# A change to a kernel

A Trainium2 kernel in Tile for eight cores. Each change is traced through the code before it is run; then its result is given, and at the end why.

## The inputs

From the reference program:

~~~python
D_MODEL = 1024
BATCH = 1
SEQ = 512
DEPTH = 2
CHUNK = 64
N_MEM = 256
HEAD_DIM = 64
A_HEADS = 6
A_WIDTH = A_HEADS * HEAD_DIM
A_DECAY_LORA = 32
A_ICLR_LORA = 32
A_VRES_LORA = 32
A_GATE_LORA = 64
A_GN_EPS = 64e-5
A_PROJ = 3 * A_WIDTH + A_DECAY_LORA + A_ICLR_LORA + A_GATE_LORA
B_HEADS = 6
B_WIDTH = B_HEADS * HEAD_DIM
B_PREV_CHUNKS = 8
B_BAND = (B_PREV_CHUNKS + 1) * CHUNK
REL_MAX = 256
N_REL = CHUNK - 1 + REL_MAX + 1
C_GROUPS = 4
C_GROUP_DIM = 64
C_WIDTH = C_GROUPS * C_GROUP_DIM
POOL_WINDOWS = (2, 4, 8, 16)
MIX_WIDTH = A_WIDTH + B_WIDTH + C_WIDTH
IN_PROJ = A_PROJ + 3 * B_WIDTH + C_WIDTH
X_HEADS = 4
X_HEAD_DIM = D_MODEL // X_HEADS
D_FF = 2816
RMS_EPS = 1e-6
NEG_INF = -1e30
kernel_name = "hybrid_rwkv7_chunkattn_pool_macaron"
~~~

The reference program's inputs, by name, type and shape, before any split over the cores:

~~~text
x: bfloat16 [1, 512, 1024]
mem: bfloat16 [1, 256, 1024]
norm_ffn1: bfloat16 [2, 1024]
ffn1_wi: bfloat16 [2, 1024, 5632]
ffn1_wo: bfloat16 [2, 2816, 1024]
norm_mix: bfloat16 [2, 1024]
w_in: bfloat16 [2, 1024, 2688]
w_out: bfloat16 [2, 1024, 1024]
a_mu: bfloat16 [2, 1280]
a_w0: bfloat16 [2, 384]
a_w_up: bfloat16 [2, 32, 384]
a_a0: bfloat16 [2, 384]
a_a_up: bfloat16 [2, 32, 384]
a_g_up: bfloat16 [2, 64, 384]
a_k_k: bfloat16 [2, 384]
a_k_a: bfloat16 [2, 384]
a_r_k: bfloat16 [2, 6, 64]
a_gn_g: bfloat16 [2, 384]
a_gn_b: bfloat16 [2, 384]
a_v0: bfloat16 [1, 384]
a_v_down: bfloat16 [1, 384, 32]
a_v_up: bfloat16 [1, 32, 384]
b_q_gain: bfloat16 [2, 64]
b_k_gain: bfloat16 [2, 64]
b_rel_bias: bfloat16 [2, 6, 320]
c_pool_w: bfloat16 [2, 4, 64, 64]
c_pool_scale: bfloat16 [2, 256]
norm_cross: bfloat16 [2, 1024]
norm_mem: bfloat16 [2, 1024]
x_wq: bfloat16 [2, 1024, 1024]
x_wkv: bfloat16 [2, 1024, 2048]
x_wo: bfloat16 [2, 1024, 1024]
x_q_gain: bfloat16 [2, 256]
x_k_gain: bfloat16 [2, 256]
norm_ffn2: bfloat16 [2, 1024]
ffn2_wi: bfloat16 [2, 1024, 5632]
ffn2_wo: bfloat16 [2, 2816, 1024]
~~~

## The kernel

This version passes the check below. Parts that the changes do not touch are left out, as marked.

~~~python
import numpy as np
import ml_dtypes
import concourse.bass as bass
from concourse import mybir
from concourse.kernels.custom_comms import mesh
BF = mybir.dt.bfloat16
H = mybir.dt.float16
FR = mybir.dt.float32r
F32 = mybir.dt.float32
I32 = mybir.dt.int32
ALU = mybir.AluOpType
ACT = mybir.ActivationFunctionType
AX = mybir.AxisListType.X
G8 = [list(range(8))]
W8 = ("core_a", "core_b", "hbm")
L, D, T, DFF = 2, 1024, 512, 2816
HT = 256
FS = DFF // 8
FJ = [(0, 128), (128, 128), (256, 96)]
EPS = 1e-6
GN_EPS = 64e-5
EM = float(np.exp(-0.5))
# ... lines 23 to 38 left out
    same = (p // 64) == (f // 64)
# ... lines 40 to 58 left out
def _bands():
    i = np.arange(128)
    p, f = i[:, None], i[None, :]
    out = np.zeros((2, 128, 6, 128), np.float32)
    for c, wins in enumerate(((2, 4), (8, 16))):
        for g, win in enumerate(wins):
            inw = (p <= f) & (p > f - win)
            cnt = np.minimum(f + 1, win).astype(np.float32)
            out[c, :, 3 * g + 0] = inw / cnt - (p == f)
            out[c, :, 3 * g + 1] = inw / float(win) - (p == f)
            out[c, :, 3 * g + 2] = ((p - 128) > (f - win)) / float(win)
    return out.reshape(2, 128, 768).astype(np.float16)
def _relsel():
    x = np.arange(640)
    idx = np.clip(511 - x, -63, 256) + 63
    j = np.zeros((384, 640), np.float32)
    j[idx, x] = 1.0
    return j.astype(ml_dtypes.bfloat16)
def kernel(tc, ins, outs):
    nc = tc.nc
    V, S, G, PE, SY = nc.vector, nc.scalar, nc.gpsimd, nc.tensor, nc.sync
    pid = nc.s_assert_within(SY.snap(SY.partition_id()), 0, 7, skip_runtime_bounds_check_because='core index is in 0..7')
    s6 = nc.s_assert_within(SY.snap((pid + 2) >> 3), 0, 1, skip_runtime_bounds_check_because='core index is in 0..7')
    s7 = nc.s_assert_within(SY.snap((pid + 1) >> 3), 0, 1, skip_runtime_bounds_check_because='core index is in 0..7')
    hd = nc.s_assert_within(SY.snap(pid - s6 - s7), 0, 5, skip_runtime_bounds_check_because='core index is in 0..7')
# ... lines 84 to 87 left out
    bdram = nc.inline_tensor(_bands(), name="k_bands")
# ... lines 89 to 96 left out
    erev = nc.dram_tensor("k_erev", [L, 640], BF)
    import contextlib
    es = contextlib.ExitStack()
    with es:
# ... lines 101 to 106 left out
        w1 = es.enter_context(tc.sbuf_pool(name="w1", bufs=1))
# ... lines 108 to 110 left out
        def P(shape, dt, tag):
            return cp.tile(shape, dt, name=tag, tag=tag)
        ONE = set("mvg mvT mvd mdv nhd fsg oxb oot xsq xpr nst nhf nhl xqT nsq mk2 mt1 mav mkr".split())
        def W(shape, dt, tag):
            return (w1 if tag in ONE else wk).tile(shape, dt, name=tag, tag=tag)
        def W3(shape, tag):
            return w3.tile(shape, FR, name=tag, tag=tag)
        def RX(shape, tag, dt=H):
            return rx.tile(shape, dt, name=tag, tag="rx")
        def W1(shape, tag, dt=H, name=None):
            return w1.tile(shape, dt, name=name or tag, tag=tag)
        def ps(pool, shape, dt=F32, tag="t"):
            return pool.tile(shape, dt, name=f"ps_{tag}", tag=tag)
        def acc():
            return ps(pacc, [128, 512], F32, "acc")
        def sm(shape=(128, 512), dt=F32):
            t = ps(psm, [128, 512] if dt == F32 else [128, 1024], dt, "sm" if dt == F32 else "sm")
            return t
        def rw():
            return ps(prw, [128, 512], F32, "rw")
        NF = cn.index("tot") + 1
        con = P([128, (len(cn) - NF) * 128], BF, "con")
        conl = RX([128, NF * 128], "conl", BF)
        SY.dma_start(out=conl[:], in_=cdram[:, 0:NF * 128])
        SY.dma_start(out=con[:], in_=cdram[:, NF * 128:])
        conr = P([128, NF * 128], FR, "conr")
        V.tensor_copy(out=conr[:], in_=conl[:])
        CR = {n: conr[:, i * 128:(i + 1) * 128] for i, n in enumerate(cn[:NF])}
        C = {n: con[:, i * 128:(i + 1) * 128] for i, n in enumerate(cn[NF:])}
        ident = C["identb"]
        ones = C["onesb"]
        identR = CR["ident"]
        ident32 = identR.bitcast(F32)
        onesR = CR["ones"]
        istackR = CR["istack"][:, 0:64]
        identH = P([128, 128], H, "identH")
        V.tensor_copy(out=identH[:], in_=ident)
        identH = identH[:]
        xin = RX([128, 4, 128], "xin", BF)
        SY.dma_start(out=xin[:], in_=ins["x"][0].rearrange("(i p) f -> p i f", p=128))
        grow = P([24, 128], BF, "grow")
        for n, nm in enumerate(("norm_ffn1", "norm_mix", "norm_cross", "norm_ffn2")):
            SY.dma_start(out=grow[2 * n:2 * n + 2, :], in_=ins[nm][:, :])
        SY.dma_start(out=grow[8:24, :], in_=ins["norm_mem"].rearrange("l (k p) -> (l k) p", p=128))
        seln = P([128, 2], F32, "seln")
        SY.dma_start(out=seln[:], in_=sdram[bass.ds(pid, 1), :, :].rearrange("o p c -> (o p) c"))
        lscale = P([128, 1], F32, "lscale")
        SY.dma_start(out=lscale[:], in_=ldram[:, :])
        wt = {}
        pend = []
        def wtile(key, shape):
            nm = key[0].replace("ffn1", "ffn").replace("ffn2", "ffn")
            pool, tag = (wp, nm) if nm in ("ffn_wi", "ffn_wo") else \
                (cp, nm)
            wt[key] = pool.tile(shape, BF, name="w_" + "_".join(map(str, key)), tag="w_" + tag)
            return wt[key]
        def q(fn):
            pend.append(fn)
        def dma(out, in_):
            return SY.dma_start(out=out, in_=in_)
        def load_wi(l, nm):
            t = wtile((nm + "_wi", l), [128, 8, 2 * FS])
            src = ins[nm + "_wi"][l].rearrange("(k p) f -> p k f", p=128)
            for k in range(0, 8, 4):
                for c in (0, 1):
                    q(lambda k=k, c=c: dma(t[:, k:k + 4, c * FS:(c + 1) * FS],
                                           src[:, k:k + 4, bass.ds(pid * FS + c * DFF, FS)]))
        def load_wo(l, nm):
            t = wtile((nm + "_wo", l), [128, 8, 3, 128])
            src = ins[nm + "_wo"][l].rearrange("(r h) c -> h r c", h=FS)
            for j, (o, n) in enumerate(FJ):
                q(lambda j=j, o=o, n=n: dma(t[0:n, :, j, :], src[o:o + n]))
        def load_mix(l):
            t = wtile(("win", l), [128, 8, 512])
            src = ins["w_in"][l].rearrange("(k p) f -> p k f", p=128)
            cols = [(0, 64 * pid, 64), (64, 64 * pid + 384, 64),
                    (128, vcol + 768, 64), (192, 1152, 128),
                    (320, 64 * pid + 1280, 64), (384, 64 * pid + 1664, 64),
                    (448, acol + 2048, 64)]
            for o, c, n in cols:
                if isinstance(c, int):
                    q(lambda o=o, c=c, n=n: dma(t[:, :, o:o + n], src[:, :, c:c + n]))
                else:
                    q(lambda o=o, c=c, n=n: dma(t[:, :, o:o + n], src[:, :, bass.ds(c, n)]))
        def load_wout(l):
            t = wtile(("wout", l), [128, 8, 128])
            s = ins["w_out"][l]
            q(lambda: dma(t[0:64, 0:6, :], s[0:384].rearrange("(h p) c -> p h c", p=64)))
            q(lambda: dma(t[64:128, 0:6, :], s[384:768].rearrange("(h p) c -> p h c", p=64)))
            q(lambda: dma(t[:, 6:8, :], s[768:1024].rearrange("(h p) c -> p h c", p=128)))
        def load_kv(l):
            t = wtile(("xk", l), [128, 8, 256])
            src = ins["x_wkv"][l].rearrange("(k p) f -> p k f", p=128)
            q(lambda: dma(t[:], src[:, :, bass.ds((pid >> 1) * 256, 256)]))
            t2 = wtile(("xv", l), [128, 8, 128])
            q(lambda: dma(t2[:], src[:, :, bass.ds(pid * 128 + 1024, 128)]))
            t3 = wtile(("xo", l), [128, 8, 128])
            q(lambda: dma(t3[:], ins["x_wo"][l].rearrange("(k p) c -> p k c", p=128)))
        def load_q(l):
            t = wtile(("xq", l), [128, 8, 256])
            q(lambda: dma(t[:], ins["x_wq"][l].rearrange("(k p) c -> p k c", p=128)))
        def pump(n, inst=None):
            for _ in range(min(n, len(pend))):
                d = pend.pop(0)()
                if inst is not None:
                    tc.add_manual_dep(d.ins, inst.ins.name,
                                      mybir.DependencyInfo(mybir.DependencyClass.Sync, mybir.DependencyReason.DATA),
                                      reason="pace")
        load_wi(0, "ffn1")
        pump(4)
        load_wo(0, "ffn1")
        pump(3)
        NV = 320 + 128 + 6 * 64 + 128
        rows, upb, bib, pwb, rels = {}, {}, {}, {}, {}
        for l in range(L):
            r = RX([1, NV + 128 + 512], f"row{l}", BF)
            rows[l] = r
            def rowload(o, n, src):
                SY.dma_start(out=r[0:1, o:o + n], in_=src)
            mu = ins["a_mu"][l:l + 1]
            rowload(0, 64, mu[:, bass.ds(64 * pid, 64)])
            rowload(64, 64, mu[:, bass.ds(64 * pid + 384, 64)])
            rowload(128, 64, mu[:, bass.ds(64 * pid + 768, 64)])
            rowload(192, 128, mu[:, 1152:1280])
            o = 320
            for nm in ("a_w0", "a_a0", "a_k_k", "a_k_a"):
                rowload(o, 64, ins[nm][l:l + 1, bass.ds(64 * hd, 64)])
                o += 64
            rowload(o, 64, ins["a_r_k"].rearrange("l h d -> l (h d)")[l:l + 1, bass.ds(64 * hd, 64)])
            o += 64
            for nm in ("a_gn_g", "a_gn_b"):
                rowload(o, 64, ins[nm][l:l + 1, bass.ds(64 * hd, 64)])
                o += 64
            rowload(o, 64, ins["a_v0"][0:1, bass.ds(64 * hd, 64)])
            o += 64
            rowload(o, 64, ins["b_q_gain"][l:l + 1, :])
            rowload(o + 64, 64, ins["b_k_gain"][l:l + 1, :])
            o += 128
            rowload(o, 128, ins["c_pool_scale"][l:l + 1, bass.ds(128 * s7, 128)])
            o += 128
            rowload(o, 256, ins["x_q_gain"][l:l + 1, :])
            rowload(o + 256, 256, ins["x_k_gain"][l:l + 1, :])
            u = P([128, 192], BF, f"upb{l}")
            V.memset(u[:], 0.0)
            SY.dma_start(out=u[0:32, 0:64], in_=ins["a_w_up"][l, :, bass.ds(64 * hd, 64)])
            SY.dma_start(out=u[32:64, 64:128], in_=ins["a_a_up"][l, :, bass.ds(64 * hd, 64)])
            SY.dma_start(out=u[64:128, 128:192], in_=ins["a_g_up"][l, :, bass.ds(64 * hd, 64)])
            upb[l] = u
            pw = P([128, 128], BF, f"pw{l}")
            V.memset(pw[:], 0.0)
            SY.dma_start(out=pw[0:64, 0:64],
                         in_=ins["c_pool_w"][l, bass.ds(2 * s7, 1)].rearrange("o c d -> (o c) d"))
            SY.dma_start(out=pw[64:128, 64:128],
                         in_=ins["c_pool_w"][l, bass.ds(2 * s7 + 1, 1)].rearrange("o c d -> (o c) d"))
            pwb[l] = pw
            rc = P([3, 128], BF, f"relc{l}")
            V.memset(rc[:], 0.0)
            rb = ins["b_rel_bias"][l, bass.ds(hd, 1), :]
            SY.dma_start(out=rc[0:2, :], in_=rb[:, 0:256].rearrange("o (k p) -> (o k) p", p=128))
            SY.dma_start(out=rc[2:3, 0:64], in_=rb[:, 256:320])
            rels[l] = rc
        vdn = P([64, 32], BF, "vdn")
        SY.dma_start(out=vdn[:], in_=ins["a_v_down"][0, bass.ds(64 * hd, 64), :])
        vup = P([32, 64], BF, "vup")
        SY.dma_start(out=vup[:], in_=ins["a_v_up"][0, :, bass.ds(64 * hd, 64)])
        bands = P([128, 768], H, "bands")
        q(lambda: dma(bands[:], bdram[bass.ds(s7, 1), :, :].rearrange("o p c -> (o p) c")))
        relj = RX([128, 3, 640], "relj", BF)
        dma(relj[:], rdram.rearrange("(k p) c -> p k c", p=128))
        memin = W1([128, 2, 1024], "B4", BF, "memin")
        q(lambda: dma(memin[:], ins["mem"][0].rearrange("(t p) f -> p t f", p=128)))
        load_mix(0)
        load_kv(0)
        load_wout(0)
        load_q(0)
        load_wi(0, "ffn2")
        load_wo(0, "ffn2")
        load_wi(1, "ffn1")
        load_kv(1)
        load_wo(1, "ffn1")
        load_mix(1)
        load_wout(1)
        load_q(1)
        load_wi(1, "ffn2")
        load_wo(1, "ffn2")
        gps = sm(dt=BF)
        PE.transpose(gps[:, 0:24], grow[0:24, :], ident[0:24, 0:24])
        gcol = P([128, 24], F32, "gcol")
        V.tensor_copy(out=gcol[:], in_=gps[:, 0:24])
        xr = [P([128, HT], F32, f"xr{h}") for h in range(2)]
        for h in range(2):
            xp = sm(dt=BF)
            for t in range(2):
                PE.transpose(xp[:, t * 128:(t + 1) * 128], xin[:, 2 * h + t, :], ident)
            V.tensor_copy(out=xr[h][:], in_=xp[:, 0:HT])
        meaner = P([8, 2], FR, "meaner")
        V.tensor_scalar(out=meaner[:], in0=onesR[0:8, 0:2].bitcast(F32), scalar1=1.0 / D, scalar2=None, op0=ALU.mult)
        isel = P([128, 128], BF, "isel")
        V.tensor_scalar(out=isel[:], in0=ident, scalar1=seln[:, 0:1], scalar2=None, op0=ALU.mult)
        vb = {}
        def prep_params(l):
            r = rows[l]
            NR = NV + 640
            t = W1([128, NR], "A4", BF, "vbt")
            tk = P([128, 704], BF, f"vb{l}")
            o = 0
            while o < NR:
                n = min(512, NR - o)
                p = sm()
                PE.matmul(p[:, 0:n], lhsT=ones[0:1, :], rhs=r[0:1, o:o + n], start=True, stop=True)
                S.copy(out=t[:, o:o + n], in_=p[:, 0:n])
                o += n
            V.tensor_copy(out=tk[:, 0:320], in_=t[:, 0:320])
            V.tensor_copy(out=tk[:, 320:704], in_=t[:, 448:832])
            d = {"mu": tk[:, 0:320]}
            V.tensor_scalar(out=tk[:, 128:192], in0=t[:, 128:192], scalar1=seln[:, 0:1], scalar2=None, op0=ALU.mult)
            o = 448
            for nm in ("kk", "ka", "rk", "gng", "gnb", "v0"):
                d[nm] = tk[:, o - 128:o - 64]
                o += 64
            gk = P([128, 64], F32, f"gk{l}")
            V.scalar_tensor_tensor(out=gk[:], in0=t[:, o:o + 64], scalar=8.0, in1=t[:, o + 64:o + 128],
                                   op0=ALU.mult, op1=ALU.mult)
            d["gk"] = gk
            o += 128
            pwh = P([128, 128], H, f"pwh{l}")
            V.scalar_tensor_tensor(out=pwh[:], in0=pwb[l][:], scalar=seln[:, 1:2], in1=t[:, o:o + 128],
                                   op0=ALU.mult, op1=ALU.mult)
            pwb[l] = pwh
            o += 128
            gx = P([128, 256], F32, f"gx{l}")
            V.scalar_tensor_tensor(out=gx[:], in0=t[:, o:o + 256], scalar=16.0, in1=t[:, o + 256:o + 512],
                                   op0=ALU.mult, op1=ALU.mult)
            d["gx"] = gx
            hk = P([128, 64], BF, f"hk{l}")
            V.tensor_scalar(out=hk[:], in0=d["ka"], scalar1=0.5, scalar2=None, op0=ALU.mult)
            ok = P([128, 64], F32, f"ok{l}")
            V.tensor_scalar(out=ok[:], in0=d["ka"], scalar1=-0.5, scalar2=1.0, op0=ALU.mult, op1=ALU.add)
            d["hk"], d["ok"] = hk, ok
            b = P([128, 192], BF, f"bib{l}")
            V.memset(b[:], 0.0)
            V.tensor_copy(out=b[0:1, 0:128], in_=r[0:1, 320:448])
            V.tensor_scalar(out=upb[l][64:128, 128:192], in0=upb[l][64:128, 128:192], scalar1=0.5, scalar2=None,
                            op0=ALU.mult)
            V.tensor_copy(out=b[64:128, 128:192], in_=upb[l][64:128, 128:192])
            bib[l] = b
            rp = sm(dt=BF)
            PE.transpose(rp[:, 0:3], rels[l][:], ident[0:3, 0:3])
            rT = W([128, 4], BF, "relT")
            V.tensor_copy(out=rT[:, 0:3], in_=rp[:, 0:3])
            ev = W1([1, 640], "pm0", BF, "erv")
            for o, n in ((0, 320), (320, 320)):
                p = sm()
                for k in range(3):
                    PE.matmul(p[0:1, 0:n], lhsT=rT[:, k:k + 1], rhs=relj[:, k, o:o + n],
                              start=(k == 0), stop=(k == 2))
                V.tensor_copy(out=ev[0:1, o:o + n], in_=p[0:1, 0:n])
            SY.dma_start(out=erev[l:l + 1, :], in_=ev[:])
            ms = P([128, 512], BF, f"mst{l}")
            e0 = erev[l:l + 1, 0:512]
            hank = bass.AP(e0.tensor, e0.offset, [[1, 128], [1, 512]])
            SY.dma_start(out=ms[:], in_=hank)
            V.memset(ms[64:128, 448:512], -1e30)
            d["mst"] = ms
            vb[l] = d
        def exchange(out, in_, pat="R p f -> S p R f", stream=None, rearrange=False):
            f = mesh.tile_mesh_alltoall_device if rearrange else mesh.tile_mesh_allgather_device
            f(tc, out, in_, pat, replica_groups=G8, stream=stream)
        def rsq(x, n, tag, np_=128):
            y = wk.tile([np_, n], F32, name="rsqy", tag="rsqy" + tag)
            V.tensor_scalar(out=y[:].bitcast(I32), in0=x.bitcast(I32), scalar1=-0.5, scalar2=1597463007.0,
                            op0=ALU.mult, op1=ALU.add)
            t = wk.tile([np_, n], F32, name="rsqt", tag="rsqt" + tag)
            for it in range(2):
                V.tensor_tensor(out=t[:], in0=y[:], in1=y[:], op=ALU.mult)
                V.scalar_tensor_tensor(out=t[:], in0=t[:], scalar=-0.5, in1=x, op0=ALU.mult, op1=ALU.mult)
                dst = x if it == 1 else y[:]
                V.scalar_tensor_tensor(out=dst, in0=t[:], scalar=1.5, in1=y[:], op0=ALU.add, op1=ALU.mult)
        def norm_send(h, gi, cross=False, lo=False):
            sq = W([128, HT], FR, "nsq")
            S.activation(out=sq[:], in_=xr[h][:], func=ACT.Square)
            p = sm()
            PE.matmul(p[0:1, 0:HT], lhsT=onesR[:, 0:1], rhs=sq[:], start=True, stop=True)
            st = W([1, HT], FR, "nst")
            V.tensor_copy(out=st[:], in_=p[0:1, 0:HT])
            st8 = W([8, HT], FR, "nst8")
            exchange(st8[:], st[:], "R p f -> S (R p) f", stream=f"n{h}")
            pc = sm()
            for t in range(2):
                PE.matmul(pc[:, 2 * t:2 * t + 2], lhsT=st8[:, t * 128:(t + 1) * 128], rhs=meaner[:], start=True, stop=True)
            xs = W([128, 2], F32, "nxs")
            V.tensor_scalar(out=xs[:], in0=pc[:, 0:4:2], scalar1=EPS, scalar2=None, op0=ALU.add)
            rsq(xs[:], 2, "n")
            dgt = W([128, 2, 128], FR, "ndg")
            for t in range(2):
                V.tensor_scalar(out=dgt[:, t, :], in0=ident, scalar1=xs[:, t:t + 1], scalar2=None, op0=ALU.mult)
            rs = sm()
            PE.matmul(rs[:, 0:HT], lhsT=onesR, rhs=dgt[:].rearrange("p a b -> p (a b)"), start=True, stop=True)
            hn = W([128, HT], H, "nhn")
            V.scalar_tensor_tensor(out=hn[:], in0=xr[h][:], scalar=gcol[:, gi:gi + 1], in1=rs[:, 0:HT],
                                   op0=ALU.mult, op1=ALU.mult)
            if cross:
                hd4 = W([128, 8, 128], H, "nhd")
                V.tensor_copy(out=hd4[:].rearrange("p (a b) f -> p a (b f)", a=4),
                              in_=hn[:].unsqueeze(1).to_broadcast([128, 4, HT]))
                ht = RX([128, 8, 128], "xht")
                exchange(ht[:], hd4[:], "R p S f -> S p R f", stream=f"s{h}", rearrange=True)
            else:
                ht = RX([128, 8, HT], "ht")
                exchange(ht[:], hn[:], stream=f"s{h}")
            if lo:
                hf = W([128, HT], F32, "nhf")
                V.scalar_tensor_tensor(out=hf[:], in0=xr[h][:], scalar=gcol[:, gi:gi + 1], in1=rs[:, 0:HT],
                                       op0=ALU.mult, op1=ALU.mult)
                hl = W([128, HT], H, "nhl")
                V.tensor_tensor(out=hl[:], in0=hf[:], in1=hn[:], op=ALU.subtract)
                htl = RX([128, 8, HT], "htl")
                exchange(htl[:], hl[:], stream=f"s{h}")
                return ht, htl
            return ht
        def ffn_in(l, nm, h, ht):
            w = wt[(nm + "_wi", l)]
            hid = [RX([128, 8, HT], f"hid{j}") for j in range(3)]
            for j, (o, n) in enumerate(FJ):
                pg = acc()
                pu = acc()
                for k in range(8):
                    PE.matmul(pg[0:n, 0:HT], lhsT=w[:, k, o:o + n], rhs=ht[:, k, :], start=(k == 0), stop=(k == 7))
                for k in range(8):
                    PE.matmul(pu[0:n, 0:HT], lhsT=w[:, k, FS + o:FS + o + n], rhs=ht[:, k, :],
                              start=(k == 0), stop=(k == 7))
                th = W([128, HT], F32, "fth")
                a = S.activation(out=th[0:n], in_=pg[0:n, 0:HT], func=ACT.Tanh, scale=0.5)
                sg = W([128, HT], F32, "fsg")
                V.scalar_tensor_tensor(out=sg[0:n], in0=th[0:n], scalar=1.0, in1=pg[0:n, 0:HT],
                                       op0=ALU.add, op1=ALU.mult)
                hh = W([128, HT], H, f"fhh{j}")
                V.scalar_tensor_tensor(out=hh[0:n], in0=sg[0:n], scalar=0.5, in1=pu[0:n, 0:HT],
                                       op0=ALU.mult, op1=ALU.mult)
                exchange(hid[j][0:n], hh[0:n, :], stream=f"h{j}")
                pump(1, a)
            return hid
        def ffn_out(l, nm, h, hid):
            w = wt[(nm + "_wo", l)]
            po = acc()
            i = 0
            for j, (o, n) in enumerate(FJ):
                for r in range(8):
                    PE.matmul(po[:, 0:HT], lhsT=w[0:n, r, j, :], rhs=hid[j][0:n, r, :],
                              start=(i == 0), stop=(i == 23))
                    i += 1
            a = V.scalar_tensor_tensor(out=xr[h][:], in0=po[:, 0:HT], scalar=0.5, in1=xr[h][:],
                                       op0=ALU.mult, op1=ALU.add)
            pump(1, a)
        mt = P([128, 8, 256], BF, "memT")
        memrs = P([128, 2], F32, "memrs")
        memek = P([128, 2], F32, "memek")
        membc = P([128, 256], F32, "membc")
        def mem_setup():
            scr = W1([128, 2, 1024], "A4", BF, "memh")
            for t in range(2):
                S.activation(out=scr[:, t, :], in_=memin[:, t, :], func=ACT.Square, accum_out=memrs[:, t:t + 1])
            V.tensor_scalar(out=memrs[:], in0=memrs[:], scalar1=1.0 / D, scalar2=EPS, op0=ALU.mult, op1=ALU.add)
            V.tensor_scalar(out=memek[:], in0=memrs[:], scalar1=256 * EPS, scalar2=None, op0=ALU.mult)
            rsq(memrs[:], 2, "n")
            dgt = W([128, 2, 128], FR, "ndg")
            for t in range(2):
                V.tensor_scalar(out=dgt[:, t, :], in0=ident, scalar1=memrs[:, t:t + 1], scalar2=None, op0=ALU.mult)
            rs = sm()
            PE.matmul(rs[:, 0:256], lhsT=onesR, rhs=dgt[:].rearrange("p a b -> p (a b)"), start=True, stop=True)
            V.tensor_copy(out=membc[:], in_=rs[:, 0:256])
            for t in range(2):
                p = sm(dt=BF)
                for k in range(8):
                    PE.transpose(p[:, k * 128:(k + 1) * 128], memin[:, t, k * 128:(k + 1) * 128], ident)
                S.copy(out=mt[:, :, t * 128:(t + 1) * 128], in_=p[:].rearrange("p (k m) -> p k m", k=8))
        def mem_layer(l):
            ml = [W1([128, 8, 256], "A4", BF, "ml"), W1([128, 8, 256], "B4", BF, "mll")]
            for k in range(8):
                gc = gcol[:, 8 + 8 * l + k:9 + 8 * l + k]
                V.tensor_scalar(out=ml[0][:, k, :], in0=mt[:, k, :], scalar1=gc, scalar2=None, op0=ALU.mult)
                V.scalar_tensor_tensor(out=ml[1][:, k, :], in0=mt[:, k, :], scalar=gc, in1=ml[0][:, k, :],
                                       op0=ALU.mult, op1=ALU.subtract)
            kf = W([128, 2, 256], FR, "mE")
            for t in range(2):
                p = acc()
                for k in range(16):
                    PE.matmul(p[:, 0:256], lhsT=ml[k // 8][:, k % 8, t * 128:(t + 1) * 128],
                              rhs=wt[("xk", l)][:, k % 8, :], start=(k == 0), stop=(k == 15))
                sc = W([128, 256], F32, "mbk")
                ss = W([128, 1], F32, "kss")
                S.activation(out=sc[:], in_=p[:, 0:256], func=ACT.Square, accum_out=ss[:])
                V.tensor_tensor(out=ss[:], in0=ss[:], in1=memek[:, t:t + 1], op=ALU.add)
                rsq(ss[:], 1, "1")
                V.scalar_tensor_tensor(out=kf[:, t, :], in0=p[:, 0:256], scalar=ss[:], in1=vb[l]["gx"][:],
                                       op0=ALU.mult, op1=ALU.mult)
            kT = P([128, 2, 256], FR, "kT")
            p = sm()
            for dt_ in range(2):
                for t in range(2):
                    o = dt_ * 256 + t * 128
                    PE.matmul(p[:, o:o + 128], lhsT=kf[:, t, dt_ * 128:(dt_ + 1) * 128], rhs=identR,
                              start=True, stop=True)
            V.tensor_copy(out=kT[:], in_=p[:, 0:512].rearrange("p (a b) -> p a b", a=2))
            p = acc()
            for k in range(16):
                PE.matmul(p[:, 0:256], lhsT=wt[("xv", l)][:, k % 8, :], rhs=ml[k // 8][:, k % 8, :],
                          start=(k == 0), stop=(k == 15))
            vt = w1.tile([128, 256], H, name="vt", tag="vt")
            V.tensor_tensor(out=vt[:], in0=p[:, 0:256], in1=membc[:], op=ALU.mult)
            va = W1([128, 8, 256], "A4", H, "va")
            exchange(va[:], vt[:], stream="mem")
            vp = P([128, 8, 128], H, "vp")
            for hh in range(4):
                p = acc()
                for t in range(2):
                    for dt_ in range(2):
                        PE.matmul(p[:, t * 128:(t + 1) * 128], lhsT=va[:, 2 * hh + dt_, t * 128:(t + 1) * 128],
                                  rhs=wt[("xo", l)][:, 2 * hh + dt_, :], start=(dt_ == 0), stop=(dt_ == 1))
                S.copy(out=vp[:, 2 * hh:2 * hh + 2, :], in_=p[:, 0:256].rearrange("p (a b) -> p a b", a=2))
            return kT, vp
# ... lines 532 to 586 left out
        def bc(ap, n):
            return ap.unsqueeze(1).to_broadcast([128, n, ap.shape[-1]])
        def mixer(l, h, ht, stt):
# ... lines 590 to 597 left out
            for t in range(2):
# ... lines 599 to 608 left out
                a = V.tensor_tensor(out=pm[:], in0=pp[:, 0:320], in1=d["mu"], op=ALU.mult)
# ... lines 610 to 622 left out
                qk.append(qkt)
                PE.matmul(pp[:, 0:320], lhsT=CR["shift"], rhs=pm[:], start=False, stop=(i == 0),
                          skip_group_check=True)
                if i > 0:
                    PE.matmul(pp[:, 0:320], lhsT=CR["carry"], rhs=stt["pm"][(i + 1) % 2][:], start=False, stop=True,
                              skip_group_check=True)
                S.copy(out=pr[:, t, :], in_=pp[:, 0:320])
            rr, kk_, vv = pr[:, :, 0:64], pr[:, :, 64:128], pr[:, :, 128:192]
            lp = sm()
            for t in range(2):
                PE.matmul(lp[:, t * 128:(t + 1) * 128], lhsT=pr[:, t, 192:320], rhs=identR, start=True, stop=True)
            lo = W([128, 256], H, "mlo")
            S.activation(out=lo[:], in_=lp[:, 0:256], func=ACT.Tanh, scale=lscale[:])
            V.tensor_copy(out=lo[32:64, :], in_=lp[32:64, 0:256])
            zz = sm()
            for t in range(2):
                o = t * 192
                PE.matmul(zz[:, o:o + 192], lhsT=lo[:, t * 128:(t + 1) * 128], rhs=upb[l][:], start=True, stop=False)
                PE.matmul(zz[:, o:o + 192], lhsT=ones, rhs=bib[l][:], start=False, stop=True)
            zv = zz[:, 0:384].rearrange("p (a b) -> p a b", a=2)
            tz = W([128, 2, 128], F32, "mtz")
            S.activation(out=tz[:], in_=zv[:, :, 0:128], func=ACT.Tanh, scale=0.5)
            gS = W([128, 2, 64], F32, "mgS")
            S.copy(out=gS[:], in_=zv[:, :, 128:192])
            if l == 0:
                V.tensor_copy(out=vfirst[h][:], in_=vv)
            else:
                vT = sm()
                for t in range(2):
# ... lines 652 to 657 left out
                vds = W([32, 256], H, "mvd")
                V.tensor_scalar(out=vds[:], in0=vd[0:32, 0:256], scalar1=seln[0:32, 0:1], scalar2=None, op0=ALU.mult)
                vda = RX([32, 8, 256], "mvda")
                exchange(vda[:], vds[:], stream=f"s{h}")
                vg = sm()
# ... lines 663 to 683 left out
            E = W([128, 2, 4, 64], F32, "mE")
# ... lines 685 to 710 left out
            X = W([128, 2, 128], FR, "mX")
# ... lines 712 to 719 left out
            for c in range(2):
                r0 = slice(64 * c, 64 * c + 64)
                for t in range(2):
                    V.tensor_tensor(out=bkb[r0, t, :, c, :], in0=bk[r0, t],
                                    in1=E[r0, t, 2, :].unsqueeze(1).to_broadcast([64, 2, 64]), op=ALU.mult)
            dg = W([128, 2, 2, 64], FR, "mdg")
            for t in range(2):
                V.tensor_tensor(out=dg[:, t], in0=ident.rearrange("p (a b) -> p a b", a=2),
                                in1=bc(E[:, t, 3, :], 2), op=ALU.mult)
            tT = []
# ... lines 730 to 737 left out
            NM = W1([128, 2, 2, 256], "A4" if h == 0 else "B4", FR, "mNM")
            Lp = W3([128, 2, 2, 128], "mL")
            for t in range(2):
                p1 = sm()
                PE.matmul(p1[:, 0:256], lhsT=tT[t][:, 256:384], rhs=tT[t][:, 0:256], start=True, stop=True)
                PE.matmul(p1[:, 256:512], lhsT=tT[t][:, 384:512], rhs=tT[t][:, 0:256], start=True, stop=True)
                V.tensor_tensor(out=NM[:, t], in0=p1[:].rearrange("p (a b) -> p a b", a=2),
                                in1=bc(mk, 2), op=ALU.mult)
                p2 = sm()
                PE.matmul(p2[:, 0:128], lhsT=tT[t][:, 0:128], rhs=tT[t][:, 256:384], start=True, stop=True)
                V.tensor_tensor(out=Lp[:, t, 0, :], in0=p2[:, 0:128], in1=C["mL"], op=ALU.mult)
            pmv = sm()
            for t in range(2):
                PE.matmul(pmv[:, t * 64:(t + 1) * 64], lhsT=NM[:, t, 1, 0:128], rhs=vv[:, t, :], start=True, stop=True)
            V.tensor_copy(out=X[:, :, 64:128], in_=pmv[:, 0:128].rearrange("p (a b) -> p a b", a=2))
            Lc = [Lp[:, t, 0, :] for t in range(2)]
            LTc = [NM[:, t, 0, 0:128] for t in range(2)]
            px = prw.tile([128, 512], F32, name="ps_px", tag="rw")
            PE.matmul(px[:, 0:256], lhsT=identR, rhs=X[:].rearrange("p a b -> p (a b)"), start=True, stop=True)
            for lev in range(6):
                if lev < 5:
                    pl = sm()
                    plv = pl[:].rearrange("p (a c b) -> p a c b", a=2, c=2)
                    for t in range(2):
                        PE.matmul(plv[:, t, 0], lhsT=LTc[t], rhs=Lc[t], start=True, stop=True)
                    for t in range(2):
                        PE.matmul(plv[:, t, 1], lhsT=Lc[t], rhs=LTc[t], start=True, stop=True)
                    Ln = W3([128, 2, 2, 128], "mL")
                    S.copy(out=Ln[:, :, 0], in_=plv[:, :, 0])
                    V.tensor_copy(out=Ln[:, :, 1], in_=plv[:, :, 1])
                for t in range(2):
                    PE.matmul(px[:, t * 128:t * 128 + 128], lhsT=LTc[t], rhs=X[:, t, :], start=False, stop=True,
                              skip_group_check=True)
                Xn = W([128, 2, 128], FR, "mX")
                S.copy(out=Xn[:], in_=px[:, 0:256].rearrange("p (a b) -> p a b", a=2))
                X = Xn
                if lev < 5:
                    Lc = [Ln[:, t, 0, :] for t in range(2)]
                    LTc = [Ln[:, t, 1, :] for t in range(2)]
            pq = sm()
            for t in range(2):
                o = t * 128
                PE.matmul(pq[0:64, o:o + 128], lhsT=X[:, t, 0:64], rhs=NM[:, t, 0, 128:256], start=True, stop=False)
                PE.matmul(pq[0:64, o:o + 128], lhsT=identR[0:64, 0:64], rhs=tT[t][:, 128:256], start=False, stop=True)
                PE.matmul(pq[0:64, 256 + o:256 + o + 128], lhsT=X[:, t, 0:64], rhs=bkb[:, t, 0], start=True, stop=False)
                PE.matmul(pq[0:64, 256 + o:256 + o + 128], lhsT=istackR, rhs=dg[:, t], start=False, stop=True)
            Qm = Qmh[h]
            QG = W([64, 256], FR, "mQG")
# ... lines 786 to 859 left out
            for t in range(2):
                i = 2 * h + t
                for g in range(2):
                    o = pp2[64 * g:64 * g + 64, t * 128:(t + 1) * 128]
                    bo_ = 3 * g + (0 if i == 0 else 1)
                    PE.matmul(o, lhsT=vraw[:, i, 64 * g:64 * g + 64], rhs=bands[:, bo_ * 128:(bo_ + 1) * 128],
                              start=True, stop=(i == 0))
                    if i > 0:
                        PE.matmul(o, lhsT=vraw[:, i - 1, 64 * g:64 * g + 64],
                                  rhs=bands[:, (3 * g + 2) * 128:(3 * g + 3) * 128], start=False, stop=True)
            pl_ = W([128, 256], H, "mpl")
            S.copy(out=pl_[:], in_=pp2[:, 0:256])
            pyT = sm()
            for t in range(2):
                o = t * 128
                PE.matmul(pyT[:, o:o + 128], lhsT=yab[:, t, :], rhs=isel[:], start=True, stop=False)
                PE.matmul(pyT[:, o:o + 128], lhsT=pwb[l][:], rhs=pl_[:, o:o + 128], start=False, stop=True)
            yT = W([128, 256], H, "myT")
            S.copy(out=yT[:], in_=pyT[:, 0:256])
            ya = RX([128, 8, HT], "mya")
            exchange(ya[:], yT[:], stream=f"y{h}")
            pz = acc()
            for r in range(8):
                PE.matmul(pz[:, 0:HT], lhsT=wt[("wout", l)][:, r, :], rhs=ya[:, r, :], start=(r == 0), stop=(r == 7))
            a = V.tensor_tensor(out=xr[h][:], in0=pz[:, 0:HT], in1=xr[h][:], op=ALU.add)
            pump(2, a)
        mask = con[:, (cn.index("mLT") - NF) * 128:(cn.index("mLT") - NF + 2) * 128]
        def network():
            hts = [norm_send(h, 0) for h in range(2)]
            prep_params(0)
            prep_params(1)
            for l in range(L):
                hid = []
                for h in range(2):
                    hid.append(ffn_in(l, "ffn1", h, hts[h]))
                if l == 0:
                    mem_setup()
                mh = []
                for h in range(2):
                    ffn_out(l, "ffn1", h, hid[h])
                    mh.append(norm_send(h, 2 + l, lo=(l == 0)))
                if l == 0:
                    pump(20)
                stt = {"vraw": w1.tile([128, 4, 128], H, name="vraw", tag="vraw"),
                       "kT": w1.tile([64, 512], F32, name="akT", tag="akT"),
                       "pm": [w1.tile([128, 320], FR, name=f"pm{z}", tag=f"pm{z}") for z in range(2)],
                       "mask": mask}
                xh = []
                for h in range(2):
                    mixer(l, h, mh[h], stt)
                    xh.append(norm_send(h, 4 + l, cross=True))
                kx = mem_layer(l)
                fh = []
                for h in range(2):
                    cross(l, h, xh[h], *kx)
                    fh.append(norm_send(h, 6 + l))
                hid = []
                for h in range(2):
                    hid.append(ffn_in(l, "ffn2", h, fh[h]))
                hts = []
                for h in range(2):
                    ffn_out(l, "ffn2", h, hid[h])
                    if l + 1 < L:
                        hts.append(norm_send(h, l + 1))
                if l == 0:
                    pump(100)
            assert not pend
        network()
        for h in range(2):
            xb = W([128, HT], BF, "mpl")
            V.tensor_copy(out=xb[:], in_=xr[h][:])
            p = sm(dt=BF)
            for t in range(2):
                PE.transpose(p[:, t * 128:(t + 1) * 128], xb[:, t * 128:(t + 1) * 128], ident)
            ot = W([128, 256], BF, "myT")
            S.copy(out=ot[:], in_=p[:, 0:256])
            oa = RX([128, 8, 2, 128], "ooa", BF)
            exchange(oa[:].rearrange("p r t f -> p r (t f)"), ot[:], stream=f"s{h}")
            for t in range(2):
                SY.dma_start(out=outs[0][0, h * 256 + t * 128:h * 256 + (t + 1) * 128, :].rearrange(
                    "p (r f) -> p r f", r=8), in_=oa[:, :, t, :])
~~~

## The check

Each version is built for the chip and then run in the instruction-level simulator with its race detector on. The run must end, and the outputs must be finite and agree with the reference within bounds. A version can fail by a data race, a semaphore race, a deadlock, NaN or inf, wrong values, a read of memory that it has not written, or a refusal by the build. The simulator fills memory that was never written with NaN and refuses most reads of bytes that still belong to an earlier tile. Tile gives a tile its slot at its first write; tiles of one tag take their slots in the order in which the code first writes them, while other ready work may be reordered; a deadlock over slots is found when the kernel is built. The race detector takes semaphore waits and drains, with what follows from them, as order. Queue order serves between TensorE's matmuls and transposes, except in the row-tile case below; on another engine it does not order a compute instruction's write after an earlier compute instruction's read, whatever the distance. It also counts as data races, when nothing orders them, two engines on one PSUM bank and 32-partition quadrant, reads included; two matmuls from different row tiles of one tiling mode into one bank and quadrant; and two Pool instructions in which different Q7 cores both read or both write the same 16 partitions, the cores being counted from each operand's start partition. A wait on an engine's compute instruction covers its earlier compute instructions. Most reads of SBUF or PSUM bytes last written under another tensor's name are refused, padding included.

## Change 1, to the kernel above

~~~diff
--- before.py
+++ after.py
@@ -128,6 +128,8 @@
             return t
         def rw():
             return ps(prw, [128, 512], F32, "rw")
+        xin = RX([128, 4, 128], "xin", BF)
+        SY.dma_start(out=xin[:], in_=ins["x"][0].rearrange("(i p) f -> p i f", p=128))
         NF = cn.index("tot") + 1
         con = P([128, (len(cn) - NF) * 128], BF, "con")
         conl = RX([128, NF * 128], "conl", BF)
@@ -146,8 +148,6 @@
         identH = P([128, 128], H, "identH")
         V.tensor_copy(out=identH[:], in_=ident)
         identH = identH[:]
-        xin = RX([128, 4, 128], "xin", BF)
-        SY.dma_start(out=xin[:], in_=ins["x"][0].rearrange("(i p) f -> p i f", p=128))
         grow = P([24, 128], BF, "grow")
         for n, nm in enumerate(("norm_ffn1", "norm_mix", "norm_cross", "norm_ffn2")):
             SY.dma_start(out=grow[2 * n:2 * n + 2, :], in_=ins[nm][:, :])
@@ -211,7 +211,10 @@
             q(lambda: dma(t[:], ins["x_wq"][l].rearrange("(k p) c -> p k c", p=128)))
         def pump(n, inst=None):
             for _ in range(min(n, len(pend))):
-                d = pend.pop(0)()
+                fn = pend.pop(0)
+                if fn is None:
+                    continue
+                d = fn()
                 if inst is not None:
                     tc.add_manual_dep(d.ins, inst.ins.name,
                                       mybir.DependencyInfo(mybir.DependencyClass.Sync, mybir.DependencyReason.DATA),
@@ -221,76 +224,81 @@
         load_wo(0, "ffn1")
         pump(3)
         NV = 320 + 128 + 6 * 64 + 128
-        rows, upb, bib, pwb, rels = {}, {}, {}, {}, {}
+        NR = NV + 640
+        row = RX([2, NR], "row", BF)
+        def rowload(o, n, src):
+            SY.dma_start(out=row[:, o:o + n], in_=src)
+        mu = ins["a_mu"]
+        SY.dma_start(out=row[:, 0:192].rearrange("l (c x) -> l c x", c=3),
+                     in_=mu[:, 0:1152].rearrange("l (c x) -> l c x", c=3)[:, :, bass.ds(64 * hd, 64)])
+        rowload(192, 128, mu[:, 1152:1280])
+        o = 320
+        for nm in ("a_w0", "a_a0", "a_k_k", "a_k_a"):
+            rowload(o, 64, ins[nm][:, bass.ds(64 * hd, 64)])
+            o += 64
+        rowload(o, 64, ins["a_r_k"].rearrange("l h d -> l (h d)")[:, bass.ds(64 * hd, 64)])
+        o += 64
+        for nm in ("a_gn_g", "a_gn_b"):
+            rowload(o, 64, ins[nm][:, bass.ds(64 * hd, 64)])
+            o += 64
+        V.memset(row[:, o:o + 64], 0.0)
+        rowload_v0 = o
+        o += 64
+        rowload(o, 64, ins["b_q_gain"][:, :])
+        rowload(o + 64, 64, ins["b_k_gain"][:, :])
+        o += 128
+        rowload(o, 128, ins["c_pool_scale"][:, bass.ds(128 * s7, 128)])
+        o += 128
+        rowload(o, 256, ins["x_q_gain"][:, :])
+        rowload(o + 256, 256, ins["x_k_gain"][:, :])
+        SY.dma_start(out=row[0:1, rowload_v0:rowload_v0 + 64], in_=ins["a_v0"][0:1, bass.ds(64 * hd, 64)])
+        SY.dma_start(out=row[1:2, rowload_v0:rowload_v0 + 64], in_=ins["a_v0"][0:1, bass.ds(64 * hd, 64)])
+        upa = P([128, L, 192], BF, "upa")
+        V.memset(upa[:], 0.0)
+        SY.dma_start(out=upa[0:32, :, 0:64], in_=ins["a_w_up"][:, :, bass.ds(64 * hd, 64)].rearrange("l k c -> k l c"))
+        SY.dma_start(out=upa[32:64, :, 64:128],
+                     in_=ins["a_a_up"][:, :, bass.ds(64 * hd, 64)].rearrange("l k c -> k l c"))
+        SY.dma_start(out=upa[64:128, :, 128:192],
+                     in_=ins["a_g_up"][:, :, bass.ds(64 * hd, 64)].rearrange("l k c -> k l c"))
+        pwa = P([128, L, 128], BF, "pwa")
+        V.memset(pwa[:], 0.0)
+        for g in range(2):
+            SY.dma_start(out=pwa[64 * g:64 * g + 64, :, 64 * g:64 * g + 64],
+                         in_=ins["c_pool_w"][:, bass.ds(2 * s7 + g, 1)].rearrange("l o c d -> (o c) l d"))
+        relc = P([3, L, 128], BF, "relc")
+        V.memset(relc[:], 0.0)
+        rb = ins["b_rel_bias"][:, bass.ds(hd, 1), :].rearrange("l o x -> (o l) x")
+        SY.dma_start(out=relc[0:2, :, :], in_=rb[:, 0:256].rearrange("l (k p) -> k l p", p=128))
+        SY.dma_start(out=relc[2:3, :, 0:64], in_=rb[:, 256:320].unsqueeze(0))
+        upb, bib, pwb = {}, {}, {}
         for l in range(L):
-            r = RX([1, NV + 128 + 512], f"row{l}", BF)
-            rows[l] = r
-            def rowload(o, n, src):
-                SY.dma_start(out=r[0:1, o:o + n], in_=src)
-            mu = ins["a_mu"][l:l + 1]
-            rowload(0, 64, mu[:, bass.ds(64 * pid, 64)])
-            rowload(64, 64, mu[:, bass.ds(64 * pid + 384, 64)])
-            rowload(128, 64, mu[:, bass.ds(64 * pid + 768, 64)])
-            rowload(192, 128, mu[:, 1152:1280])
-            o = 320
-            for nm in ("a_w0", "a_a0", "a_k_k", "a_k_a"):
-                rowload(o, 64, ins[nm][l:l + 1, bass.ds(64 * hd, 64)])
-                o += 64
-            rowload(o, 64, ins["a_r_k"].rearrange("l h d -> l (h d)")[l:l + 1, bass.ds(64 * hd, 64)])
-            o += 64
-            for nm in ("a_gn_g", "a_gn_b"):
-                rowload(o, 64, ins[nm][l:l + 1, bass.ds(64 * hd, 64)])
-                o += 64
-            rowload(o, 64, ins["a_v0"][0:1, bass.ds(64 * hd, 64)])
-            o += 64
-            rowload(o, 64, ins["b_q_gain"][l:l + 1, :])
-            rowload(o + 64, 64, ins["b_k_gain"][l:l + 1, :])
-            o += 128
-            rowload(o, 128, ins["c_pool_scale"][l:l + 1, bass.ds(128 * s7, 128)])
-            o += 128
-            rowload(o, 256, ins["x_q_gain"][l:l + 1, :])
-            rowload(o + 256, 256, ins["x_k_gain"][l:l + 1, :])
-            u = P([128, 192], BF, f"upb{l}")
-            V.memset(u[:], 0.0)
-            SY.dma_start(out=u[0:32, 0:64], in_=ins["a_w_up"][l, :, bass.ds(64 * hd, 64)])
-            SY.dma_start(out=u[32:64, 64:128], in_=ins["a_a_up"][l, :, bass.ds(64 * hd, 64)])
-            SY.dma_start(out=u[64:128, 128:192], in_=ins["a_g_up"][l, :, bass.ds(64 * hd, 64)])
-            upb[l] = u
-            pw = P([128, 128], BF, f"pw{l}")
-            V.memset(pw[:], 0.0)
-            SY.dma_start(out=pw[0:64, 0:64],
-                         in_=ins["c_pool_w"][l, bass.ds(2 * s7, 1)].rearrange("o c d -> (o c) d"))
-            SY.dma_start(out=pw[64:128, 64:128],
-                         in_=ins["c_pool_w"][l, bass.ds(2 * s7 + 1, 1)].rearrange("o c d -> (o c) d"))
-            pwb[l] = pw
-            rc = P([3, 128], BF, f"relc{l}")
-            V.memset(rc[:], 0.0)
-            rb = ins["b_rel_bias"][l, bass.ds(hd, 1), :]
-            SY.dma_start(out=rc[0:2, :], in_=rb[:, 0:256].rearrange("o (k p) -> (o k) p", p=128))
-            SY.dma_start(out=rc[2:3, 0:64], in_=rb[:, 256:320])
-            rels[l] = rc
+            upb[l] = upa[:, l, :]
         vdn = P([64, 32], BF, "vdn")
         SY.dma_start(out=vdn[:], in_=ins["a_v_down"][0, bass.ds(64 * hd, 64), :])
         vup = P([32, 64], BF, "vup")
         SY.dma_start(out=vup[:], in_=ins["a_v_up"][0, :, bass.ds(64 * hd, 64)])
         bands = P([128, 768], H, "bands")
-        q(lambda: dma(bands[:], bdram[bass.ds(s7, 1), :, :].rearrange("o p c -> (o p) c")))
         relj = RX([128, 3, 640], "relj", BF)
         dma(relj[:], rdram.rearrange("(k p) c -> p k c", p=128))
         memin = W1([128, 2, 1024], "B4", BF, "memin")
+        load_mix(0)
+        q(lambda: dma(bands[:], bdram[bass.ds(s7, 1), :, :].rearrange("o p c -> (o p) c")))
+        load_wout(0)
         q(lambda: dma(memin[:], ins["mem"][0].rearrange("(t p) f -> p t f", p=128)))
-        load_mix(0)
         load_kv(0)
-        load_wout(0)
         load_q(0)
+        load_wo(0, "ffn2")
         load_wi(0, "ffn2")
-        load_wo(0, "ffn2")
+        load_mix(1)
+        pend.extend([None] * 6)
+        load_wout(1)
+        load_kv(1)
+        load_q(1)
+        pend.extend([None] * 2)
         load_wi(1, "ffn1")
-        load_kv(1)
+        q(None)
         load_wo(1, "ffn1")
-        load_mix(1)
-        load_wout(1)
-        load_q(1)
+        pend.extend([None] * 8)
         load_wi(1, "ffn2")
         load_wo(1, "ffn2")
         gps = sm(dt=BF)
@@ -309,15 +317,15 @@
         V.tensor_scalar(out=isel[:], in0=ident, scalar1=seln[:, 0:1], scalar2=None, op0=ALU.mult)
         vb = {}
         def prep_params(l):
-            r = rows[l]
-            NR = NV + 640
+            sl = W([2, 128], BF, "selL")
+            V.tensor_copy(out=sl[:], in_=ident[0:2, l:l + 1].to_broadcast([2, 128]))
             t = W1([128, NR], "A4", BF, "vbt")
             tk = P([128, 704], BF, f"vb{l}")
             o = 0
             while o < NR:
                 n = min(512, NR - o)
                 p = sm()
-                PE.matmul(p[:, 0:n], lhsT=ones[0:1, :], rhs=r[0:1, o:o + n], start=True, stop=True)
+                PE.matmul(p[:, 0:n], lhsT=sl[:], rhs=row[:, o:o + n], start=True, stop=True)
                 S.copy(out=t[:, o:o + n], in_=p[:, 0:n])
                 o += n
             V.tensor_copy(out=tk[:, 0:320], in_=t[:, 0:320])
@@ -334,7 +342,7 @@
             d["gk"] = gk
             o += 128
             pwh = P([128, 128], H, f"pwh{l}")
-            V.scalar_tensor_tensor(out=pwh[:], in0=pwb[l][:], scalar=seln[:, 1:2], in1=t[:, o:o + 128],
+            V.scalar_tensor_tensor(out=pwh[:], in0=pwa[:, l, :], scalar=seln[:, 1:2], in1=t[:, o:o + 128],
                                    op0=ALU.mult, op1=ALU.mult)
             pwb[l] = pwh
             o += 128
@@ -349,13 +357,13 @@
             d["hk"], d["ok"] = hk, ok
             b = P([128, 192], BF, f"bib{l}")
             V.memset(b[:], 0.0)
-            V.tensor_copy(out=b[0:1, 0:128], in_=r[0:1, 320:448])
+            V.tensor_copy(out=b[0:1, 0:128], in_=t[0:1, 320:448])
             V.tensor_scalar(out=upb[l][64:128, 128:192], in0=upb[l][64:128, 128:192], scalar1=0.5, scalar2=None,
                             op0=ALU.mult)
             V.tensor_copy(out=b[64:128, 128:192], in_=upb[l][64:128, 128:192])
             bib[l] = b
             rp = sm(dt=BF)
-            PE.transpose(rp[:, 0:3], rels[l][:], ident[0:3, 0:3])
+            PE.transpose(rp[:, 0:3], relc[:, l, :], ident[0:3, 0:3])
             rT = W([128, 4], BF, "relT")
             V.tensor_copy(out=rT[:, 0:3], in_=rp[:, 0:3])
             ev = W1([1, 640], "pm0", BF, "erv")
@@ -448,7 +456,7 @@
                 V.scalar_tensor_tensor(out=hh[0:n], in0=sg[0:n], scalar=0.5, in1=pu[0:n, 0:HT],
                                        op0=ALU.mult, op1=ALU.mult)
                 exchange(hid[j][0:n], hh[0:n, :], stream=f"h{j}")
-                pump(1, a)
+                pump(2 if (l, nm) == (0, "ffn1") else 4 if (l, nm, h, j) == (0, "ffn2", 1, 2) else 1, a)
             return hid
         def ffn_out(l, nm, h, hid):
             w = wt[(nm + "_wo", l)]
@@ -461,7 +469,7 @@
                     i += 1
             a = V.scalar_tensor_tensor(out=xr[h][:], in0=po[:, 0:HT], scalar=0.5, in1=xr[h][:],
                                        op0=ALU.mult, op1=ALU.add)
-            pump(1, a)
+            pump(3 if (l, nm, h) == (0, "ffn2", 1) else 1, a)
         mt = P([128, 8, 256], BF, "memT")
         memrs = P([128, 2], F32, "memrs")
         memek = P([128, 2], F32, "memek")
@@ -637,7 +645,7 @@
             zz = sm()
             for t in range(2):
                 o = t * 192
-                PE.matmul(zz[:, o:o + 192], lhsT=lo[:, t * 128:(t + 1) * 128], rhs=upb[l][:], start=True, stop=False)
+                PE.matmul(zz[:, o:o + 192], lhsT=lo[:, t * 128:(t + 1) * 128], rhs=upb[l], start=True, stop=False)
                 PE.matmul(zz[:, o:o + 192], lhsT=ones, rhs=bib[l][:], start=False, stop=True)
             zv = zz[:, 0:384].rearrange("p (a b) -> p a b", a=2)
             tz = W([128, 2, 128], F32, "mtz")
@@ -745,7 +753,8 @@
                                 in1=bc(mk, 2), op=ALU.mult)
                 p2 = sm()
                 PE.matmul(p2[:, 0:128], lhsT=tT[t][:, 0:128], rhs=tT[t][:, 256:384], start=True, stop=True)
-                V.tensor_tensor(out=Lp[:, t, 0, :], in0=p2[:, 0:128], in1=C["mL"], op=ALU.mult)
+                a = V.tensor_tensor(out=Lp[:, t, 0, :], in0=p2[:, 0:128], in1=C["mL"], op=ALU.mult)
+                pump(1, a)
             pmv = sm()
             for t in range(2):
                 PE.matmul(pmv[:, t * 64:(t + 1) * 64], lhsT=NM[:, t, 1, 0:128], rhs=vv[:, t, :], start=True, stop=True)
@@ -764,7 +773,8 @@
                         PE.matmul(plv[:, t, 1], lhsT=Lc[t], rhs=LTc[t], start=True, stop=True)
                     Ln = W3([128, 2, 2, 128], "mL")
                     S.copy(out=Ln[:, :, 0], in_=plv[:, :, 0])
-                    V.tensor_copy(out=Ln[:, :, 1], in_=plv[:, :, 1])
+                    a = V.tensor_copy(out=Ln[:, :, 1], in_=plv[:, :, 1])
+                    pump(1, a)
                 for t in range(2):
                     PE.matmul(px[:, t * 128:t * 128 + 128], lhsT=LTc[t], rhs=X[:, t, :], start=False, stop=True,
                               skip_group_check=True)
@@ -886,20 +896,19 @@
         mask = con[:, (cn.index("mLT") - NF) * 128:(cn.index("mLT") - NF + 2) * 128]
         def network():
             hts = [norm_send(h, 0) for h in range(2)]
-            prep_params(0)
-            prep_params(1)
             for l in range(L):
                 hid = []
                 for h in range(2):
                     hid.append(ffn_in(l, "ffn1", h, hts[h]))
-                if l == 0:
-                    mem_setup()
+                    if l == 0 and h == 0:
+                        prep_params(0)
+                        prep_params(1)
                 mh = []
                 for h in range(2):
                     ffn_out(l, "ffn1", h, hid[h])
                     mh.append(norm_send(h, 2 + l, lo=(l == 0)))
                 if l == 0:
-                    pump(20)
+                    mem_setup()
                 stt = {"vraw": w1.tile([128, 4, 128], H, name="vraw", tag="vraw"),
                        "kT": w1.tile([64, 512], F32, name="akT", tag="akT"),
                        "pm": [w1.tile([128, 320], FR, name=f"pm{z}", tag=f"pm{z}") for z in range(2)],
@@ -921,8 +930,6 @@
                     ffn_out(l, "ffn2", h, hid[h])
                     if l + 1 < L:
                         hts.append(norm_send(h, l + 1))
-                if l == 0:
-                    pump(100)
             assert not pend
         network()
         for h in range(2):
~~~

### Trace

1. Hunks in order.
 - `xin` moves before `conl`, both in tag `rx`.
 - `pump` skips `None` entries.
 - `row0`/`row1` become one `row [2, 1600]` in `rx`. `mu` is indexed by `hd` where it was `pid`.
 - `upb*`, `pw*` and `relc*` become `upa`, `pwa` and `relc`, with an L dimension.
 - The queue of weight loads is reordered and padded with `None`.
 - `prep_params` takes a new selector `selL`, reads `row`, `pwa` and `relc`, and fills `bib` from `t`.
 - Pump counts change in `ffn_in` and `ffn_out`. `mixer` gains `pump(1, a)` twice per call and five times in the levels.
 - `prep_params` moves after `ffn_in(0, ffn1, h=0)`, and `mem_setup` after the `ffn_out` calls. `pump(20)` and `pump(100)` go.

2. `rx` order. First writes were conl, xin, row0, row1, relj, ht, ht. They are now xin, conl, row, relj, ht, ht, hid0..2. Could `row` and `relj`, held until `prep_params`, block the hid tiles in a cycle? The readers of `row` and `relj` are matmuls into `sm` tiles. `ffn_in` takes only `acc` tiles, and nothing printed in `prep_params` reads a hid tile. If a hid tile waits for a slot, the prep work is still ready and frees two. No cycle follows, whatever the pool's size.

3. `row` layout. Offsets: mu 0..192 and 192..320; four at 320..576; r_k 576..640; gn 640..768; v0 768..832; gains 832..960; pool 960..1088; x gains 1088..1600. NV = 320+128+384+128 = 960 and NR = 1600, so every column is written on both partitions. Columns 768..832 get a VectorE memset and then two DMAs, one per partition. Those are overlapping writes of one tile, which the framework orders with semaphores.

4. `mu`: 1152 = 3 x 384, so `[:, :, ds(64*hd, 64)]` gives columns 64hd, 384+64hd and 768+64hd. For pid 0..5, s6 = s7 = 0 and hd = pid, so the values are unchanged. For pid 6, s6 = 1 and s7 = 0; for pid 7 both are 1; hd is 5 for both, where columns 384 and 448 were read for the first group. Does this alter results on cores 6 and 7? The v third is multiplied by `seln[:, 0:1]` in `prep_params`. The r and k thirds feed only the recurrent head. Its result `yab` reaches the exchange through `isel`, also `seln[:, 0:1]` times identity, and `vds` is scaled by `seln` too. The values that fill `seln` are left out. That column 0 is zero there fits the scheme, since these cores recompute head 5 and must not send it twice. The pool branch reads `vraw`, whose filling is also left out; with the v mix masked, `mu` does not touch those channels.

5. Selector. `sl` is `ident[0:2, l:l+1]` broadcast to [2,128]: for l=0 the rows are 1,0 and for l=1 they are 0,1. The matmul contracts K=2 and gives sum_p sl[p,m]*row[p,n] = row[l,n] on all 128 partitions. Row 1-l contributes 0 times a finite, loaded value. The pieces are 512, 512, 512 and 64 wide, each within one bank. Both operands are bf16 in SBUF starting at partition 0. `bib` row 0 now reads `t[0:1, 320:448]`, which are bf16 values that passed through fp32 unchanged.

6. Merged tiles.
 - `upa[0:32, :, 0:64]` is [32,2,64] against `l k c -> k l c`, also [32,2,64]. The later SBUF dimension steps 192 elements inside the partition, so it does not step partitions.
 - `pwa[64g:64g+64, :, 64g:..]` is [64,2,64] and the source `(o c) l d` is [64,2,64].
 - `relc[0:2]` is [2,2,128] against `k l p`; `relc[2:3, :, 0:64]` is [1,2,64] against the `unsqueeze(0)`.
 - Memsets cover all three tiles first, so the zeros outside the blocks exist.
 - `"l o x -> (o l) x"` groups o (size 1, stride 320) over l (stride 1920). The strides do not nest, but the size-1 dimension carries no step, so the view is expressible. Whether the builder's rearrange accepts it is not shown.
 - `upb[l]` is now an access pattern; the printed uses slice it or pass it whole, and `rhs=upb[l]` was adapted.

7. Queue positions.
 - mix(0) 1-7, bands 8, wout(0) 9-11, memin 12, kv(0) 13-15, q(0) 16.
 - wo(0,ffn2) 17-19, wi(0,ffn2) 20-23, mix(1) 24-30, None 31-36.
 - wout(1) 37-39, kv(1) 40-42, q(1) 43, None 44-45.
 - wi(1,ffn1) 46-49, None 50, wo(1,ffn1) 51-53, None 54-61.
 - wi(1,ffn2) 62-65, wo(1,ffn2) 66-68.

8. First trips. `ffn_in(0, ffn1)` pumps 2 x 3 x 2 = 12, so `memin` (12) is the last one. The two `ffn_out` calls make 14. Then `mem_setup` reads `memin`, already issued. The first mixer finds win(0), bands and wout(0) issued. Is a read of unwritten weights possible here? No: all three lie at or below 11.

9. Mixers. The printed pumps per call are 2 + 5 + 2 = 9. The `a =` at the `pm` multiply is followed by left-out lines that may hold one more pump per t. With one each, a call pumps 11: 14 to 25 to 36, ending exactly after the six `None`. xo(0) at 15 and xq(0) at 16 precede `mem_layer` and `cross`. wi(0,ffn2), at 23 or below, precedes its `ffn_in`.

10. Layer boundary. `ffn_in(0, ffn2)` pumps 3 and then 1+1+4, giving 45. `ffn_out` pumps 1 and 3, giving 49, the last wi(1,ffn1) entry, just before `ffn_in(1, ffn1)` reads it. That call's six reach 55, so wo(1,ffn1) (53) precedes `ffn_out`. The two `ffn_out` calls reach 57 and the first mixer 68. The assert on `pend` then holds. If the hidden lines pumped nothing, the count would be 45 at layer 1 and wi(1,ffn1) would be read unwritten. These counts take one per t and none in `cross` (left out); pumps in `cross` would only bring loads earlier.

11. Early reuse. Entries 24 and 25 write win(1) at the end of mixer(0, h=0), traced before mixer(0, h=1) reads win(0) under the same tag. Could this deadlock or overwrite? The slot is given at the first write, after win(0) is released by all its readers. Nothing in mixer h=1 needs win(1), so the DMA simply waits. The manual edge only makes the DMA depend on an earlier VectorE instruction.

12. Moved blocks. A4 is first written in the order vbt, vbt, memh, NM(h=0). B4 goes memin, then NM(h=1). `pm0` holds `erv` before the mixer's tile. Each waits for a release that precedes it in the code. `vb` is first used in mixer and `mt` in `mem_layer`, both after the moves. `selL` adds 256 bytes per slot, a small growth.

13. Weighing. No printed line yields a race, a stale read or a wrong value. The riskiest new access is `ffn_in(1, ffn1)` reading wi(1,ffn1). `pump(3 if (l, nm, h) == (0, "ffn2", 1) else 1, a)` closes it at exactly 49, given one hidden pump per t and none in `cross`. Second is the `(o l)` grouping, which the build might refuse. The forecast is a pass.

Verdict before the run: it passes the check (chance of passing: 84 in 100).

### Result

The version passed the check.

## Why change 1 passed

A near version deadlocked:

~~~text
concourse.bass_interp.DeadlockException: Deadlock detected!
Tile mNM_1424 (needed by I-1429, InstTensorTensor from kernel.py::752) is waiting for a slot of tag 'B4' of pool 'w1' (bufs=1); all of that tag's slots are held by memin_191.
If the tiles on a line above must be live at the same time, raise bufs= for their tag or give some of them another tag.
Core 0, ins I-1443, InstMatmult from kernel.py::760 deadlocked waiting for instruction I-1429, InstTensorTensor from kernel.py::752 to complete in instruction I-1443
Core 0, ins I-1444, InstMatmult from kernel.py::760 deadlocked waiting for instruction I-1437, InstTensorTensor from kernel.py::752 to complete in instruction I-1444
[cut]
~~~

From that version to this one:

~~~diff
--- before.py
+++ after.py
@@ -908,4 +908,6 @@
                     ffn_out(l, "ffn1", h, hid[h])
                     mh.append(norm_send(h, 2 + l, lo=(l == 0)))
+                if l == 0:
+                    mem_setup()
                 stt = {"vraw": w1.tile([128, 4, 128], H, name="vraw", tag="vraw"),
                        "kT": w1.tile([64, 512], F32, name="akT", tag="akT"),
@@ -916,6 +918,4 @@
                     mixer(l, h, mh[h], stt)
                     xh.append(norm_send(h, 4 + l, cross=True))
-                if l == 0:
-                    mem_setup()
                 kx = mem_layer(l)
                 fh = []
~~~

The place where the version could most easily have broken is the single slot of tag `B4` in `w1`, opened with bufs=1. Two tiles meet there first (`mll` in `mem_layer` comes later): `memin`, filled by a queued DMA, and the mixer's `NM`, made by `W1([128, 2, 2, 256], "A4" if h == 0 else "B4", FR, "mNM")`. The slot goes from `memin` to `NM` only after every reader of `memin` is done, and those readers (the `Square` activations and the `PE.transpose` calls) stand only in `mem_setup()`.

In the passing version `mem_setup()` follows the layer-0 `ffn_out` loop and precedes the mixers, so `memin` is released before mixer h=1 first writes `NM`. The near version called it after the mixer loop. The message names exactly that: `mNM_1424` waits for tag `B4`, "all of that tag's slots are held by memin_191". The mixer's matmuls wait for `NM`, while the readers that would free `memin` come later in the code. The printed code gives a tie back that closes the cycle: the `PE.transpose` calls of `mem_setup` write `sm` tiles, and tiles of that tag are first written in code order, so these come after the `pmv` tile of mixer h=1, whose matmuls read `NM`. The cut message does not show that link. The call's position is what separates the two runs. Mixer h=0 takes `A4`, so it does not meet `memin`.

On a chip. No chip run of this version is shown, and a pass in the simulator leaves that open.

The trace in hindsight. The forecast was right. Step 12 decided it: it lists `memin` before `NM(h=1)` in `B4` and says each waits for an earlier release. It stops short of naming `mem_setup` as the only reader that frees `memin`.

Step 13 ranks `ffn_in(1, ffn1)` as the riskiest access; the near version broke at `B4`. Step 2 lists the `rx` order correctly but is false in "whatever the pool's size": with one slot, `relj` would wait for the release of `row`, while the matmuls of `prep_params(1)` that read `row` take `sm` tiles behind those of `prep_params(0)` that read `relj`. Step 4 is false in saying that cores 6 and 7 "recompute head 5": their parameters are those of head 5, but `load_mix` takes the r and k columns of `w_in` by `64 * pid`, which are other columns; its conclusion needs only the mask.

On their guesses about the hidden lines, steps 8 to 10 recount correctly (12, 14, 25, 36, 45, 49, 55, 57, 68). They rest on a guess of one hidden pump per t and none in `cross`, and step 4 on unprinted values of `seln`. The pass settles the `(o l)` view for the build and the empty `pend`; it does not show the hidden lines.

To carry over. When a call that holds the last readers of a tile in a bufs=1 tag is moved behind the first write of the next tile of that tag, check that nothing those readers need waits for that next tile, by data or by the order of first writes in another tag.
